# A change to a kernel

A Trainium2 kernel in raw Bass. Each change is traced through the code before it is run; then its result is given, and at the end why.

## The inputs

From the reference program:

~~~python
D_MODEL = 1024
BATCH = 1
SEQ = 1024
DEPTH = 1
N_META = 16
GRID_W = 64
HEAD_DIM = 64
N_Q_HEADS = 8
N_KV_HEADS = 2
GQA_GROUP = N_Q_HEADS // N_KV_HEADS
ATTN_WIDTH = N_Q_HEADS * HEAD_DIM
KV_WIDTH = N_KV_HEADS * HEAD_DIM
FOURIER_GROUPS = 8
FOURIER_GROUP_DIM = 64
FOURIER_WIDTH = FOURIER_GROUPS * FOURIER_GROUP_DIM
MIX_WIDTH = FOURIER_WIDTH + ATTN_WIDTH
IN_WIDTH = 2 * FOURIER_WIDTH + ATTN_WIDTH + 2 * KV_WIDTH + ATTN_WIDTH
SPLIT_POINTS = (FOURIER_WIDTH, 2 * FOURIER_WIDTH, 2 * FOURIER_WIDTH + ATTN_WIDTH,
                2 * FOURIER_WIDTH + ATTN_WIDTH + KV_WIDTH,
                2 * FOURIER_WIDTH + ATTN_WIDTH + 2 * KV_WIDTH)
Q_BLOCK = 128
ROPE_THETA = 10000.0
AXIS_ROT_DIM = HEAD_DIM // 2
AXIS_N_FREQ = AXIS_ROT_DIM // 2
EPS = 1e-6
ATT_HEADS = 8
ATT_WIDTH = ATT_HEADS * HEAD_DIM
CONV_GROUPS = 8
CONV_WIDTH = D_MODEL - ATT_WIDTH
CONV_K = 3
FFN_CONV_K = 3
D_FF = 2816
RMS_EPS = 1e-6
_drawn_inputs = setup_inputs
def setup_inputs(seed=0):
    out = dict(first_inputs(seed))
    for name, value in second_inputs(seed + 1).items():
        if name != "x":
            out[name + "_2"] = value
    return out
def setup_inputs(seed=0):
    import zlib
    import numpy as np
    out = dict(_drawn_inputs(seed))
    spreads = {}
    factors = {'b_fmix': 4.271, 'q_norm_g': 8.0, 'k_norm_g': 8.0}
    for name, (base, spread) in spreads.items():
        noise = np.random.default_rng([zlib.crc32(name.encode()), seed]).standard_normal(out[name].shape)
        drawn = base * np.exp(spread * noise) if base else spread * noise
        out[name] = __import__('jax').numpy.asarray(drawn.astype(out[name].dtype))
    for name, factor in factors.items():
        out[name] = (out[name] * factor).astype(out[name].dtype)
    return out
~~~

## The kernel

This version passes the check below. Parts that the changes do not touch are left out, as marked.

~~~python
from contextlib import ExitStack
import concourse.bass as bass
import numpy as np
from concourse import mybir
F32 = mybir.dt.float32
F32R = mybir.dt.float32r
ALU = mybir.AluOpType
ACT = mybir.ActivationFunctionType
AX = mybir.AxisListType.X
P = 128
D = 1024
KT = D // P
N_TOK = 1024
TT = N_TOK // P
META = 16
POS = N_TOK + META
# ... lines 17 to 21 left out
FW = 512
# ... lines 23 to 35 left out
FT = FF // P
# ... lines 37 to 62 left out
C_FIN = 0
# ... lines 64 to 70 left out
C_MIX = C_V2 + 4
C_BR = C_MIX + 9 + len(BESIDE)
C_OUT2 = C_BR + KT
C_UP = C_OUT2 + 8
C_DOWN = C_UP + 2 * FT
C_END = C_DOWN + 2 * FT
# ... lines 77 to 154 left out
    return out
PASSES = conv_passes()
def tm_signals():
    groups = []
    for h in range(2):
        groups += [(4, C_DFT + 2 * h + 1), (4, C_DFT + 2 * h + 2), (8, None)]
    groups += [(KTILES, C_KV + 2), (TT, C_Q + 4), (TT, C_OUT + 4), (TT, C_OUT + 8), (TT, C_V2 + 4),
               (TT, C_OUT2 + 4), (TT, C_OUT2 + 8)]
    out, count = [], 0
    for units, used in groups:
        for u in range(units):
            if used is not None and u == units - 1:
                out.append(("w_used", used))
            else:
# ... lines 169 to 174 stand in the diff
v_chain a_chain rs_ss rs_y consts vec_zero vec_in vec_t vec_done rope_in cw_zero cw_in cw_mm cw_hi cw_done
fi_mm fi_free rest_zero fold_sum ft_mm fc_hi fc_rest fc_lo tm_hi tail_in tail_hi tail_done ch_a
gate_sig gate3_half gate3_sig gate_half gate3_stored gate_out gate_stored f_gate_last vv_set
pr_sq pr_rope pr_t pr_hi pr_done kv_khh kv_kll kv_vhi vv_meta kdup
sc_half sc_mm sc_max sc_exp pt_mm pt_zero pt_hi pt_lo pt_meta av_mm ag_in0 ag_in1 o_inv o_bank o_out o_hi o_lo
mf_in mf_hi mf_done op_in0 op_in1 gains_in x1_out x1_stored
causal_in causal_set st_a st_v z_mm z_l z_e z_w wt_mm wt_hi wt_lo av2_mm at_hi at_out ones_set vh_hi vh_set
# ... lines 182 to 188 stand in the diff
    with ctx:
        S = {name: ctx.enter_context(nc.semaphore(name)) for name in SEMS}
        TM = tm_signals()
        base = (nc.sbuf_base + 63) // 64 * 64
        def at(name, shape, first, dt=F32):
            size = int(np.prod(shape[1:]))
            assert first + size <= TOP, (name, first + size, TOP)
            return nc.alloc_sbuf_tensor_at(name, shape, dt, offset=base + 4 * first)
        TOP = (nc.sbuf_top - base) // 4
        WS = at("w_staging", [P, 2, SLOT], 0)
        WR = at("w_ring", [P, 4, 2, SLOT], 2 * SLOT, F32R)
        c0 = 10 * SLOT
        IDENT = at("ident", [P, P], c0)
        VEC = at("vectors", [P, 3, VROWS], c0 + 128)
# ... lines 203 to 217 left out
        R1 = A0
# ... lines 219 to 221 left out
        for block_uses, first in (((N_A1,), R2 + 9216), ((N_A2, N_A4), R2 + 10240)):
            xn = at(f"xn{block_uses[0]}", [P, 2, D], first)
            for use in block_uses:
                XN[use] = xn
        GB = at("gain", [P, D], R2 + 12288)
        GROW = at("gain_rows", [KT, P], c1)
        GCOL = at("gain_columns", [P, KT], c1 + P)
        XALL = at("x_tiles", [P, KTILES, D], R2)
        FC = at("f_in", [P, 2, 2, 4, FW], R2, F32R)
# ... lines 231 to 239 left out
        JUNK0 = at("junk0", [P, D], R2 + 20224)
# ... lines 241 to 243 left out
        CHA = at("channel_a", [P, 2, HALF], R1 + 16640)
        FT1 = at("f_out", [P, 4, N_TOK], R2 + 15824)
        A1 = at("u", [P, 2, KT, POS], R1, F32R)
# ... lines 247 to 251 left out
        GE = at("gate_e", [P, 2, N_TOK], R2 + 3584)
        KV = at("k_v", [P, KTILES, PAIR], R2 + 5632)
        QS = at("q_stack", [P, HEADS, N_TOK], R2, F32R)
# ... lines 255 to 263 left out
        GE2 = at("gate_e2", [P, 2, N_TOK], T0 + 2088)
# ... lines 265 to 268 left out
        PT = at("probs_t", [P, 2, TT, 4 * P], R1, F32R)
        PTM = at("probs_t_meta", [P, 4 * P], T0 + 4648, F32R)
        GE3 = at("gate_e3", [P, N_TOK], T0 + 5168)
        MIXA = at("mixed_a", [P, 2, 4, N_TOK], R1 + 9216, F32R)
        MFR = at("mixed_f_raw", [P, 4, N_TOK], R2)
        MIXF = at("mixed_f", [P, 2, 4, N_TOK], R1, F32R)
        H = at("h", [P, TT, D], R2)
        XR = at("x_again", [P, 2, FW], R2 + 13312)
        GF = at("final_gain", [P, D], R2 + 14336)
        JUNK = at("junk", [P, D], R2 + 15360)
        A2 = at("h2", [P, 2, KT, N_TOK], R1, F32R)
        B = R1 + 16384
        QS2 = [at(f"q2_stack{i}", [P, N_TOK], B + 1024 * i, F32R) for i in range(2)]
        KHH2 = [at(f"k2_hi_hi{i}", [P, N_TOK], B + 2048 + 1024 * i, F32R) for i in range(2)]
        KLL2 = [at(f"k2_lo_lo{i}", [P, N_TOK], B + 4096 + 1024 * i, F32R) for i in range(2)]
        ZL = at("softplus_part", [P, 2, N_TOK], B + 6144)
        ZS = at("softplus", [P, 3, N_TOK], B + 8192)
# ... lines 286 to 290 left out
        PROD = at("cc_cx", [P, N_TOK + 2], c1)
        CY = at("conv_y", [P, N_TOK], c1 + 1032)
        CAUSALR = at("causal_raw", [P, P], c1 + 2056)
        ONE = at("one", [P, 2], c0 + 416)
        CTR = at("conv_raw", [P, 4, N_TOK], B)
        CTC = (at("conv_hi", [P, 4, N_TOK], B + 4096, F32R), at("conv_lo", [P, 4, N_TOK], B, F32R))
        ATR = at("att_raw", [P, 4, N_TOK], B + 17408)
        ATC = (at("att_hi", [P, 4, N_TOK], B + 8192, F32R), at("att_lo", [P, 4, N_TOK], B + 17408, F32R))
        GLD = at("merge_gates", [P, 2, 2, N_TOK], B + 12288)
        MT = at("merged", [P, 2, N_TOK], c1)
        MR = at("merged_split", [P, 2, KT, N_TOK], R1, F32R)
        Y = at("mix_out", [P, TT, D], R2)
        GP = at("post_gain", [P, D], R2 + 13312)
        JUNK2 = at("junk2", [P, D], R2 + 14336)
        XRR = at("x1_again", [P, 2, D], R2 + 15360)
        SIDE = at("w_side", [P, 2, 2, SLOT], R2 + 17408, F32R)
# ... lines 307 to 313 stand in the diff
        GL = at("last_gain", [P, D], R1 + 10240)
        JUNK3 = at("junk3", [P, D], R1 + 11264)
        PB = ctx.enter_context(nc.psum_tensor("psum", [P, 8, 512], F32))
        def pair(d):
            return PB[:, 2 * d:2 * d + 2, :].rearrange("p b n -> p (b n)")
        def pair_tiles(d):
            return PB[:, 2 * d:2 * d + 2, :].rearrange("p b (k n) -> p (b k) n", n=P)
        def tm_bank(n):
            return 4 + (n + 2 + (n >= T_Q)) % 4
        def turned_k(u):
            return PB[0:DH, u % 2, 0:PAIR].rearrange("p (g n) -> p g n", n=P)
        def slot(c):
            return WR[:, c % 4, 0, :], WR[:, c % 4, 1, :]
        def plain(r):
            return r.bitcast(F32)
# ... lines 329 to 335 left out
        def down_ready(eng, half, t):
            if t < 3:
                eng.wait_ge(S["dn_mm"], 3 * half + t + 1)
            else:
                eng.wait_ge(S["w_used"], C_DOWN + FT * (half + 1))
# ... lines 341 to 351 left out
        def mix_ready(eng, u, h):
            if h:
                eng.wait_ge(S["w_used"], C_MIX + u + 1)
# ... lines 355 to 366 left out
        for name, shape in (("gates", (2, D, N_TOK)), ("att", (512, N_TOK)), ("conv", (512, N_TOK))):
# ... lines 368 to 384 left out
        def _(sp):
# ... lines 386 to 389 left out
            for n, c in enumerate(ORDER):
# ... lines 391 to 411 left out
                for first, src in parts:
                    size = int(np.prod(src.shape[1:]))
                    dst = WS[:, n % 2, first:first + size]
                    if len(src.shape) == 3:
                        dst = dst.rearrange("p (k n) -> p k n", k=src.shape[1])
                    sp.dma_start(dst, src).then_inc(S[f"w_staged{n % 2}"], 16)
# ... lines 418 to 420 left out
            with sp.Fori(1, FT) as j:
# ... lines 422 to 426 left out
            for half in range(2):
                with sp.Fori(0, FT // 2) as j:
                    for s in range(2):
                        sp.wait_ge(S["w_split"], j * 2 + (C_DOWN + FT * half + s - 1))
# ... lines 431 to 433 left out
        def _(pool):
            def split(c, s, hi, lo, width, staged, free):
                pool.wait_ge(S[f"w_staged{s}"], staged)
                if free is not None:
                    pool.wait_ge(S["w_used"], free)
# ... lines 439 to 442 left out
                pool.tensor_tensor(lo[:, 0:width], WS[:, s, 0:width], plain(hi[:, 0:width]),
                                   ALU.subtract).then_inc(S["w_split"], 1)
# ... lines 445 to 453 left out
            pool.memset(plain(VV[:, TT, :, :]), 0.0).then_inc(S["vv_set"], 1)
            pool.memset(plain(VV[:, 0:TT, :, DH:2 * DH]), 1.0).then_inc(S["vv_set"], 1)
            pool.wait_ge(S["vv_set"], 2)
            pool.memset(plain(VV[0:META, TT, :, DH:2 * DH]), 1.0).then_inc(S["vv_set"], 1)
            pool.memset(plain(VV[META_LO:META_LO + META, TT, :, DH:2 * DH]), 1.0).then_inc(S["vv_set"], 1)
            pool.wait_ge(S["vv_set"], 4)
            def run(c_from, c_to, parts):
                whole = (c_to - c_from) // 4 * 4
                if whole:
                    with pool.Fori(0, whole // 4) as i:
# ... lines 464 to 481 left out
            def gated_lo(p):
                row, col, buf = pair_place(p)
                pool.wait_ge(S["o_hi"], p + 1)
                pool.tensor_tensor(MIXA[row, 1, p // 8, col], OT[row, buf, :], plain(MIXA[row, 0, p // 8, col]),
                                   ALU.subtract).then_inc(S["o_lo"], 1)
            pool.wait_ge(S["pr_t"], KTILES + TT)
            pool.memset(plain(PTM[:, :]), 0.0).then_inc(S["pt_zero"], 1)
            pool.wait_ge(S["pt_zero"], 1)
            for i in range(STEPS):
# ... lines 491 to 496 left out
                pool.tensor_scalar(PTM[META_VLO:META_VLO + META, t], plain(PTM[0:META, t]), 1.0, 0.0,
# ... lines 498 to 526 left out
        def _(pe):
# ... lines 528 to 532 left out
            def three(dst, sh, sl, mh, ml, first, last):
                pe.matmul(dst, sh, mh, start=first, stop=False)
                pe.matmul(dst, sh, ml, start=False, stop=False)
                return pe.matmul(dst, sl, mh, start=False, stop=last)
# ... lines 537 to 544 left out
            def tm_units(t0, units, c0, chunks, ncols, stat, before=None, after=None, follows=False, lead=1,
                         paired=True):
                def part(u, j):
# ... lines 548 to 556 left out
                    for q in range(WCH // ncols):
                        k = j * (WCH // ncols) + q
                        sh, sl = stat(u, k)
                        ins = three(PB[0:sh.shape[1], tm_bank(n), 0:ncols], sh, sl, mh[:, q * ncols:(q + 1) * ncols],
                                    ml[:, q * ncols:(q + 1) * ncols], k == 0, k == KT - 1)
                    if u == units - 1:
                        ins.then_inc(S["w_used"], 1)
# ... lines 564 to 584 left out
            def fm_unit(c, mov, banks, between=None, halves=range(2)):
                pe.wait_ge(S["w_split"], c + 1)
                sh, sl = slot(c)
                for h in halves:
                    for k in range(KT):
                        mh, ml = mov(k, h)
                        ins = three(PB[:, 2 * banks + h, :], sh[:, P * k:P * k + P], sl[:, P * k:P * k + P],
                                    mh, ml, k == 0, k == KT - 1)
                        if h == 1 and k == KT - 1:
                            ins.then_inc(S["w_used"], 1)
# ... lines 595 to 601 left out
            def fin_unit(n):
# ... lines 603 to 609 left out
                sh, sl = slot(C_FIN + f)
                for k in range(KT):
                    mh, ml = (A1[:, x, k, HALF * c:HALF * (c + 1)] for x in range(2))
                    ins = three(fin_bank(n), sh[:, P * k:P * k + P], sl[:, P * k:P * k + P], mh, ml, k == 0, k == KT - 1)
                ins.then_inc(S["w_used" if c == 3 else "fi_mm"], 1)
# ... lines 615 to 658 left out
            for h in range(2):
                for kind in range(2):
# ... lines 661 to 663 left out
                    for ct in range(4):
# ... lines 665 to 672 left out
                        for i in range(4):
                            sh, sl = (FC[:, x, kind, i, P * ct:P * ct + P] for x in range(2))
                            vh, vl = (v[:, HALF * i:HALF * (i + 1)] for v in (mh, ml))
                            three(dst, sh, sl, vh, vl, i == 0, False)
                        ins = pe.matmul(dst, FCT[0:REST_ROWS, kind, P * ct:P * ct + P], TAIL[0:REST_ROWS, 2 * h + kind, :],
                                        start=False, stop=True)
                        ins.then_inc(S["w_used"] if ct == 3 else S["tm_mm"], 1)
# ... lines 680 to 690 left out
            def kv_unit(u):
                rows = tokens_of(u)[1]
                pe.wait_ge(S["tm_free"], T_KV + u - 3)
                for j in range(2):
# ... lines 695 to 697 left out
                    for q in range(4):
                        sh, sl = a1_stat(u, 4 * j + q)
                        ins = three(PB[0:rows, tm_bank(T_KV + u), 0:PAIR], sh, sl, mh[:, PAIR * q:PAIR * (q + 1)], ml[:, PAIR * q:PAIR * (q + 1)],
                                    j == 0 and q == 0, j == 1 and q == 3)
                    if u == KTILES - 1:
                        ins.then_inc(S["w_used"], 1)
# ... lines 704 to 833 left out
            def mix(count):
                nonlocal at_unit, at_matmul
                for _ in range(count):
# ... lines 837 to 843 left out
                    sh, sl = slot(C_MIX + at_unit)
                    mh, ml = a2_half(k, h)
                    ins = pe.matmul(mix_bank(h), (sl if x == 2 else sh)[:, P * k:P * k + P], ml if x == 1 else mh,
                                    start=m == 0, stop=m == UNIT // 2 - 1)
                    if m == UNIT // 2 - 1:
                        ins.then_inc(S["w_used" if h else "mix_half"], 1)
# ... lines 850 to 913 left out
            def branch(f, br):
# ... lines 915 to 929 left out
                sh, sl = slot(C_BR + f)
                for h in range(2):
                    for k in range(4):
# ... lines 933 to 935 left out
                        ins = three(PB[:, 2 * bank + h, :], sh[:, P * q:P * q + P], sl[:, P * q:P * q + P],
                                    m[0][:, k, FW * h:FW * (h + 1)], m[1][:, k, FW * h:FW * (h + 1)], k == 0, k == 3)
                ins.then_inc(S["w_used" if br else "br_mm"], 1)
# ... lines 939 to 951 left out
            def up_half(s, h, beside=False):
                for k in range(KT):
                    sh, sl = (SIDE[:, s, 0, :], SIDE[:, s, 1, :]) if beside else slot(C_UP + s)
                    ins = three(PB[:, 2 * ((s + 2) % 4) + h, :], sh[:, P * k:P * k + P],
                                sl[:, P * k:P * k + P], A4[:, 0, k, FW * h:FW * (h + 1)],
                                A4[:, 1, k, FW * h:FW * (h + 1)], k == 0, k == KT - 1)
                if h:
                    ins.then_inc(S["w_used"], 1)
                elif s == 3:
                    ins.then_inc(S["up_half"], 1)
            for s in range(2):
# ... lines 963 to 965 left out
                up_half(s, 0, True)
# ... lines 967 to 969 left out
            for s in range(2):
                up_half(s, 1, True)
            for s in range(2, 4):
                pe.wait_ge(S["w_split"], C_UP + s + 1)
                up_half(s, 0)
                up_half(s, 1)
            with pe.Fori(1, FT // 2) as i:
                for s in range(4):
                    pe.wait_ge(S["w_split"], i * 4 + (C_UP + s + 1))
                    pe.wait_ge(S["fm_free"], i * 4 + (U_UP + s - 3))
                    up_half(s, 0)
                    up_half(s, 1)
            for half in range(2):
                def down(j, s, first=False):
                    c = C_DOWN + FT * half
                    pe.wait_ge(S["w_split"], j + (c + 1))
                    pe.wait_ge(S["dn_lo"], j + (FT * half + 1))
                    r = (c + s) % 4
                    for t in ((2, 3, 0, 1) if first and not half else range(4)):
                        if first and not half:
# ... lines 990 to 1004 stand in the diff
                for t in range(4):
                    for s in range(FT - 4, FT):
                        if t == 0:
                            pe.wait_ge(S["w_split"], c + s + 1)
                            pe.wait_ge(S["dn_lo"], FT * half + s + 1)
                        r = (c + s) % 4
                        sh, sl = (FSL[:, s - FT + 4, x, P * t:P * t + P] for x in range(2))
                        for g in range(2):
                            ins = three(PB[:, 2 * t + g, :], sh, sl, WR[:, r, 0, FW * g:FW * (g + 1)],
                                        WR[:, r, 1, FW * g:FW * (g + 1)], False, s == FT - 1)
                        if t == 3:
                            ins.then_inc(S["w_used"], 1)
                        elif s == FT - 1:
                            ins.then_inc(S["dn_mm"], 1)
        @block.scalar
        def _(act):
# ... lines 1021 to 1040 left out
            def guess_pair(s):
                if s == 0 or s == TT:
                    guess(P, s if s == 0 else 7 + s, 1, 1.0 / D, False)
                elif s < TT:
                    guess(P, s, 2, 1.0 / D, False, 7)
# ... lines 1046 to 1057 left out
            def first_guess(group):
                guess(tokens_of(group[0])[1], group[0], len(group), 1.0 / D, False)
            def first_hi(t):
# ... lines 1061 to 1063 left out
                act.activation(A1[:, 0, :, first:first + rows], pair_tiles(n % 2)[:, :, 0:rows],
                               ACT.Copy).then_inc(S["nt_hi"], 1)
            def fin_out(n):
                f, c = FIN[n]
                if c == 3:
                    act.wait_ge(S["w_used"], C_FIN + f + 1)
                else:
                    act.wait_ge(S["fi_mm"], n + 1)
                act.activation(FRAW[:, f, HALF * c:HALF * (c + 1)], fin_bank(n), ACT.Copy).then_inc(S["fi_free"], 1)
            def folded_hi(f):
                cols = slice(P * f, P * f + P)
                for h in range(2):
                    act.wait_ge(S["ft_mm"], 3 * f + h + 1)
                    act.activation(FC[:, 0, h, :, cols], PB[:, h, :].rearrange("p (i n) -> p i n", n=P),
                                   ACT.Copy).then_inc(S["fc_hi"], 1)
# ... lines 1079 to 1081 left out
                act.activation(FCT[0:REST, :, cols], rest, ACT.Copy).then_inc(S["fc_hi"], 1)
                act.activation(FCT[REST_HI:REST_HI + REST, :, cols], rest, ACT.Copy).then_inc(S["fc_rest"], 1)
# ... lines 1084 to 1115 left out
            for i in range(2):
                act.activation(CW[:, 0, i, :, :], PB[:, i, :].rearrange("p (j n) -> p j n", j=4),
                               ACT.Copy).then_inc(S["cw_hi"], 1)
            act.wait_ge(S["tail_in"], 16)
            act.activation(TAIL[:, :, :], TAILR[:, :, :], ACT.Copy).then_inc(S["tail_hi"], 1)
# ... lines 1121 to 1125 left out
            for h in range(2):
                for m in range(8):
# ... lines 1128 to 1133 left out
                    act.activation(DE[:, m // 4, 0, m % 4, :], PB[:, tm_bank(n), 0:HALF], ACT.Copy).then_inc(S["tm_hi"], 1)
# ... lines 1135 to 1141 left out
            def kv_copy(u):
                rows = tokens_of(u)[1]
                ready(T_KV + u)
                act.activation(KV[0:rows, u, :], PB[0:rows, tm_bank(T_KV + u), 0:PAIR], ACT.Copy).then_inc(S["tm_free"], 1)
# ... lines 1146 to 1151 left out
            def k_hi(u):
                first, rows = tokens_of(u)
                act.wait_ge(S["pr_t"], u + 1)
                for x in range(2):
                    act.activation(KHH[DH * x:DH * x + DH, :, first:first + rows],
                                   turned_k(u)[:, :, 0:rows], ACT.Copy).then_inc(S["kv_khh"], 1)
            act.wait_ge(S["tm_free"], T_KV)
            for u in range(KTILES):
# ... lines 1160 to 1164 left out
                act.activation(VV[0:rows, u, :, 0:DH], KV[0:rows, u, P:2 * P].rearrange("p (g d) -> p g d", g=KV_HEADS),
                               ACT.Copy).then_inc(S["kv_vhi"], 1)
                if u == TT:
                    act.activation(VV[META_LO:META_LO + META, TT, :, 0:DH],
                                   KV[0:META, TT, P:2 * P].rearrange("p (g d) -> p g d", g=KV_HEADS),
                                   ACT.Copy).then_inc(S["vv_meta"], 1)
# ... lines 1171 to 1175 left out
            for f in range(4):
                act.wait_ge(S["w_used"], C_FGATE + f + 1)
                if f >= 2:
                    act.wait_ge(S["gate_out"], f - 1)
                act.activation(GE[:, f % 2, :], pair(F_GATE_PAIRS[f]), ACT.Sigmoid).then_inc(S["gate_sig"], 1)
# ... lines 1181 to 1186 left out
            def q_hi(u):
                act.wait_ge(S["pr_t"], KTILES + u + 1)
                act.activation(QS[0:DH, :, P * u:P * u + P], pair_tiles(u % 2)[0:DH, :, :], ACT.Copy).then_inc(S["pr_hi"], 1)
# ... lines 1190 to 1199 left out
            def a_gate(f):
                act.wait_ge(S["w_used"], C_AGATE + f + 1)
                if f >= 2:
                    act.wait_ge(S["gate_stored"], 64 if f == 2 else 96)
                act.activation(GE2[:, f % 2, :], pair(A_GATE_PAIRS[f]), ACT.Sigmoid).then_inc(S["gate_sig"], 1)
            def a_gate_half(h):
                if h:
                    act.wait_ge(S["w_used"], C_AGATE + 4)
# ... lines 1208 to 1233 left out
            def probs_hi(i, groups=range(3)):
# ... lines 1235 to 1237 left out
                for g in groups:
                    n = 3 * i + g
                    act.wait_ge(S["pt_mm"], n + 1)
                    if g == 2:
                        act.activation(PTM[0:META, P * t:P * t + P], PB[0:META, 5, 0:P], ACT.Copy).then_inc(S["pt_hi"], 1)
                    else:
                        act.activation(PT[:, 0, 4 * g:4 * g + 4, P * t:P * t + P],
                                       PB[:, 3 + g, :].rearrange("p (k n) -> p k n", n=P), ACT.Copy).then_inc(S["pt_hi"], 1)
# ... lines 1246 to 1252 left out
            def attended_hi(p):
                row, col, buf = pair_place(p)
                act.wait_ge(S["o_out"], p + 1)
                act.activation(MIXA[row, 0, p // 8, col], OT[row, buf, :], ACT.Copy).then_inc(S["o_hi"], 1)
                if p % 2 and p // 2 + 2 < 2 * HEADS:
                    load_a_gate(p // 2 + 2)
            for i in range(HEADS * TT):
                if i == 1:
                    a_gate_half(0)
                if i == 2:
                    act.wait_ge(S["w_used"], C_OUT)
# ... lines 1264 to 1292 left out
            for f in range(4):
                act.activation(MIXF[:, 0, f, :], MFR[:, f, :], ACT.Copy).then_inc(S["mf_hi"], 1)
# ... lines 1295 to 1308 left out
            def hi_of_tile(n, dst, t):
                act.wait_ge(S["nt_mm"], n + 1)
                act.activation(dst[:, 0, :, P * t:P * t + P], pair_tiles(n % 2), ACT.Copy).then_inc(S["nt_hi"], 1)
            def value_copy(u):
                ready(T_V2 + u)
                act.activation(VR[:, u, :], PB[:, tm_bank(T_V2 + u), :], ACT.Copy).then_inc(S["tm_free"], 1)
# ... lines 1315 to 1335 left out
            act.activation(CAUSAL[:, :], CAUSALR[:, :], ACT.Copy).then_inc(S["causal_set"], 1)
            act.activation(IDR[:, :], IDENT[:, :], ACT.Copy).then_inc(S["causal_set"], 1)
            act.wait_ge(S["x1_stored"], 16 * TT)
            act.wait_ge(S["nt_free"], N_A4)
            def stack_hi(u, h):
                kind, cols = MIX[u][0], slice(FW * h, FW * h + FW)
                mix_ready(act, u, h)
                for x in range(2):
                    r = DH * x
                    if kind == "q":
                        act.activation(QS2[x][r:r + DH, cols], mix_bank(h)[r:r + DH, :], ACT.Copy,
                                       scale=DH ** -0.5).then_inc(S["st_a"], 1)
                    else:
                        for q in (r, DH - r):
                            act.activation(KHH2[x][q:q + DH, cols], mix_bank(h)[r:r + DH, :],
                                           ACT.Copy).then_inc(S["st_a"], 1)
            def values_hi(pair_of_heads, x):
# ... lines 1353 to 1355 left out
                act.activation(VH[:, :, x, 0, :], VR[:, :, first:first + DH], ACT.Copy).then_inc(S["vh_hi"], 1)
            def soft_part(i):
# ... lines 1358 to 1362 left out
                link(act.activation(b, pair(i % 2)[:, 0:n], ACT.Abs))
# ... lines 1364 to 1371 left out
            def weights_hi(i, g):
# ... lines 1373 to 1380 left out
                act.activation(WT[:, 0, 4 * g:4 * g + w, P * (t % 2):P * (t % 2) + P],
                               PB[:, 4, 0:P * w].rearrange("p (k n) -> p k n", n=P), ACT.Copy).then_inc(S["wt_hi"], 1)
# ... lines 1383 to 1390 left out
            def evacuate(place):
                for u, h in DONE.get(place, ()):
# ... lines 1393 to 1395 left out
                    elif kind == "cc":
# ... lines 1397 to 1399 left out
                        act.activation(PROD[:, 2 + FW * h:2 + FW * h + FW], mix_bank(h), ACT.Copy).then_inc(S["mix_a"], 1)
                    elif kind in ("ga", "gc"):
# ... lines 1402 to 1407 left out
                        act.activation(GT[:, n % 2, :], mix_bank(h), ACT.Copy).then_inc(S["mix_a"], 1)
# ... lines 1409 to 1424 left out
            def split_hi(raw, hi, f, loaded, value, done):
                act.wait_ge(S[loaded], value)
                act.activation(hi[:, f, :], raw[:, f, :], ACT.Copy).then_inc(S[done], 1)
# ... lines 1428 to 1475 left out
            for f in range(KT):
# ... lines 1477 to 1482 left out
                act.activation(MR[:, 0, f, :], MT[:, 0, :], ACT.Copy).then_inc(S["mr_hi"], 1)
            act.wait_ge(S["w_used"], C_OUT2)
# ... lines 1485 to 1487 left out
            def mix_out(m):
# ... lines 1489 to 1491 left out
                act.activation(Y[:, u, FW * c:FW * c + FW], PB[:, tm_bank(n), :], ACT.Copy).then_inc(S["tm_free"], 1)
# ... lines 1493 to 1515 left out
            act.wait_ge(S["x2_stored"], 16 * TT)
            act.wait_ge(S["nt_free"], N_A4 + TT)
            def up_steps(i, last):
                for s in range(4):
                    q, g = divmod(s, 2)
                    if last and s == 3:
                        act.wait_ge(S["up_half"], FT // 2)
                        mid_hi(0, 0, 0)
                        mid_hi(0, 1, 1)
                    act.wait_ge(S["w_used"], i * 4 + (C_UP + s + 1))
                    act.wait_ge(S["up_f"], i * 2 + (q + 1))
                    act.activation(UB[:, g, :], pair((s + 2) % 4), ACT.Copy,
                                   scale=VEC[:, 2, bass.ds(i * 2 + (q + FT * g), 1)]).then_inc(S["up_c"], 1)
                    if g:
# ... lines 1530 to 1542 stand in the diff
                act.activation(FSL[:, j - FT + 4, 0, :], FFT[:, j, FW * half:FW * half + FW], ACT.Copy).then_inc(S["dn_hi"], 1)
            with act.Fori(0, FT // 2 - 1) as i:
                up_steps(i, False)
            up_steps(FT // 2 - 1, True)
            def load_x2(m):
                act.dma_start(XF[:, m % 2, :], scratch["x2"][P * m:P * m + P, :]).then_inc(S[f"xf_in{m % 2}"], 16)
            def finish(half, s):
                if s < 4:
                    link(act.activation(JUNK3[:, :], Y2[:, s, :], ACT.Square, accum_out=SS[:, s:s + 1]))
                    guess(P, s, 1, 1.0 / D, False)
                if s:
                    m = 4 * half + s - 1
                    act.wait_ge(S["f_out"], m + 1)
                    act.dma_start(out[0, P * m:P * m + P, :], Y2[:, s - 1, :]).then_inc(S["f_stored"], 16)
                    if m + 2 < TT:
                        load_x2(m + 2)
            act.wait_ge(S["w_used"], C_DOWN)
            act.wait_ge(S["up_f"], FT + 1)
            load_tables()
# ... lines 1562 to 1584 stand in the diff
                down_ready(act, 1, t)
                link(act.activation(JUNK3[:, :], pair(t), ACT.Square, accum_out=SS[:, t:t + 1]))
                guess(P, t, 1, 1.0 / D, False)
                if t:
                    m = 4 + t - 1
                    act.wait_ge(S["f_out"], m + 1)
                    act.dma_start(out[0, P * m:P * m + P, :], Y2[:, t - 1, :]).then_inc(S["f_stored"], 16)
                    if m + 2 < TT:
                        load_x2(m + 2)
            for h in range(2):
                cols = slice(FW * h, FW * h + FW)
                act.wait_ge(S["f_out"], TT + h)
                act.dma_start(out[0, N_TOK - P:N_TOK, cols], Y2[:, 3, cols]).then_inc(S["f_stored"], 16)
            act.wait_ge(S["f_stored"], 16 * (TT + 1))
        @block.vector
        def _(v):
# ... lines 1601 to 1619 left out
            def refine_pair(s):
                if s == 0 or s == TT:
                    refine(P, s if s == 0 else 7 + s, 1, 1.0 / D, RX)
                elif s < TT:
                    refine(P, s, 2, 1.0 / D, RX, 7)
            def normalise(use, t, src, rstd, rows=P):
# ... lines 1626 to 1628 left out
                v.scalar_tensor_tensor(out=XN[use][0:rows, n % 2, :], in0=src, scalar=rstd, in1=GB[0:rows, :],
                                       op0=ALU.mult, op1=ALU.mult).then_inc(S["nt_xn"], 1)
            def lo_of_tile(n, dst, first, rows=P):
                v.wait_ge(S["nt_hi"], n - N_A1 + 1)
                v.tensor_tensor(dst[:, 1, :, first:first + rows], pair_tiles(n % 2)[:, :, 0:rows],
                                plain(dst[:, 0, :, first:first + rows]), ALU.subtract).then_inc(S["nt_free"], 1)
# ... lines 1635 to 1638 left out
            def first_refine(group):
                refine(tokens_of(group[0])[1], group[0], len(group), 1.0 / D, RX)
            def first_norm(t):
# ... lines 1642 to 1644 left out
                v.scalar_tensor_tensor(out=XN[N_A1][0:rows, n % 2, :], in0=XALL[0:rows, t, :], scalar=RX[0:rows, t:t + 1],
                                       in1=pair(3)[0:rows, :], op0=ALU.mult, op1=ALU.mult).then_inc(S["nt_xn"], 1)
            def first_lo(t):
                lo_of_tile(N_A1 + FIRST_TILES.index(t), A1, *tokens_of(t))
            def fold(f):
# ... lines 1650 to 1655 left out
                v.tensor_tensor(both[:, 1, 0:FOLD - 1], u[:, 1:FOLD], u[:, POS - 1:FOLD:-1],
                                ALU.subtract).then_inc(S["fold_sum"], 1)
            def folded_lo(f):
                cols = slice(P * f, P * f + P)
                for h in range(2):
                    v.wait_ge(S["fc_hi"], 3 * f + h + 1)
                    v.tensor_tensor(FC[:, 1, h, :, cols], PB[:, h, :].rearrange("p (i n) -> p i n", n=P),
                                    plain(FC[:, 0, h, :, cols]), ALU.subtract).then_inc(S["fc_lo"], 1)
                v.wait_ge(S["fc_hi"], 3 * f + 3)
                v.wait_ge(S["fc_rest"], f + 1)
                v.tensor_tensor(FCT[REST_LO:REST_LO + REST, :, cols], PB[0:REST, 2, 0:2 * P].rearrange("p (h n) -> p h n", n=P),
                                plain(FCT[0:REST, :, cols]), ALU.subtract).then_inc(S["fc_lo"], 1)
# ... lines 1668 to 1690 left out
            v.memset(plain(FCT[:, :, :]), 0.0).then_inc(S["rest_zero"], 1)
            v.wait_ge(S["vec_t"], 3)
            v.tensor_copy(VEC[:, :, :], PB[:, 7, 0:3 * VROWS].rearrange("p (i m) -> p i m", i=3)).then_inc(S["vec_done"], 1)
            for i in range(2):
                v.wait_ge(S["cw_hi"], i + 1)
                v.tensor_tensor(CW[:, 1, i, :, :], PB[:, i, :].rearrange("p (j n) -> p j n", j=4),
                                plain(CW[:, 0, i, :, :]), ALU.subtract).then_inc(S["cw_done"], 1)
            v.wait_ge(S["tail_hi"], 1)
            v.tensor_tensor(TAIL[REST_HI:REST_LO, :, :], TAILR[REST_HI:REST_LO, :, :], plain(TAIL[REST_HI:REST_LO, :, :]),
                            ALU.subtract).then_inc(S["tail_done"], 1)
# ... lines 1701 to 1719 left out
            for h in range(2):
                for m in range(8):
# ... lines 1722 to 1725 left out
                    v.tensor_tensor(DE[:, m // 4, 1, m % 4, :], PB[:, tm_bank(n), 0:HALF],
                                    plain(DE[:, m // 4, 0, m % 4, :]), ALU.subtract).then_inc(S["tm_free"], 1)
                skip = META - 1 if h == 0 else 0
                drop = 0 if h == 0 else 1
                for j in range(4):
# ... lines 1731 to 1734 left out
                    v.tensor_tensor(FT1[:, j, k0 + skip - META:k0 + HALF - META], CHA[:, j % 2, skip:HALF],
                                    PB[:, tm_bank(n + 1), skip:HALF], ALU.subtract).then_inc(S["tm_free"], 1)
# ... lines 1737 to 1744 left out
            def rotate_rest(n, m, q, t, rows, nh, src, YN, YC, YS, RQ):
# ... lines 1746 to 1749 left out
                ins = v.tensor_tensor(heads(YN[0:rows, 0:w]), heads(src[0:rows, 0:w]),
# ... lines 1751 to 1766 left out
            def k_lo(u):
                first, rows = tokens_of(u)
                v.wait_ge(S["kv_khh"], 2 * u + 2)
                for x in range(2):
                    v.tensor_tensor(KLL[DH * x:DH * x + DH, :, first:first + rows], turned_k(u)[:, :, 0:rows],
                                    plain(KHH[0:DH, :, first:first + rows]), ALU.subtract).then_inc(S["kv_kll"], 1)
            for u in range(KTILES):
# ... lines 1774 to 1777 left out
                mark(v.tensor_tensor(v_lo,
                                     KV[0:rows, u, P:2 * P].rearrange("p (g d) -> p g d", g=KV_HEADS),
                                     plain(VV[0:rows, u, :, 0:DH]), ALU.subtract))
# ... lines 1781 to 1786 left out
            for b in (KHH, KLL):
                v.tensor_copy(b[:, :, POS:KEYS], plain(b[:, :, 0:KEYS - POS])).then_inc(S["kdup"], 1)
            for f in range(4):
                e = GE[:, f % 2, :]
                v.wait_ge(S["gate_sig"], f + 1)
                v.tensor_tensor(e, pair(F_GATE_PAIRS[f]), e, ALU.mult).then_inc(S["fm_free"], 1)
# ... lines 1793 to 1795 left out
            def q_lo(u):
                cols = slice(P * u, P * u + P)
                v.wait_ge(S["pr_hi"], u + 1)
                v.tensor_tensor(QS[DH:P, :, cols], pair_tiles(u % 2)[0:DH, :, :], plain(QS[0:DH, :, cols]),
                                ALU.subtract).then_inc(S["pr_done"], 1)
# ... lines 1801 to 1806 left out
            def a_gate(f):
                e = GE2[:, f % 2, :]
                v.wait_ge(S["gate_sig"], 4 + f + 1)
                v.tensor_tensor(e, pair(A_GATE_PAIRS[f]), e, ALU.mult).then_inc(S["fm_free"], 1)
# ... lines 1811 to 1818 left out
            def probs_lo(i, groups=range(3)):
                t = i % 4
                for g in groups:
                    v.wait_ge(S["pt_hi"], 3 * i + g + 1)
                    if g == 2:
                        v.tensor_tensor(PTM[META_LO:META_ROWS, P * t:P * t + P], PB[0:META, 5, 0:P],
                                        plain(PTM[0:META, P * t:P * t + P]), ALU.subtract).then_inc(S["pt_lo"], 1)
                    else:
                        kts = slice(4 * g, 4 * g + 4)
                        v.tensor_tensor(PT[:, 1, kts, P * t:P * t + P], PB[:, 3 + g, :].rearrange("p (k n) -> p k n", n=P),
                                        plain(PT[:, 0, kts, P * t:P * t + P]), ALU.subtract).then_inc(S["pt_lo"], 1)
# ... lines 1830 to 1858 left out
            for f in range(4):
                v.wait_ge(S["mf_hi"], f + 1)
                v.tensor_tensor(MIXF[:, 1, f, :], MFR[:, f, :], plain(MIXF[:, 0, f, :]), ALU.subtract).then_inc(S["mf_done"], 1)
# ... lines 1862 to 1885 left out
            def values_lo(pair_of_heads, x):
                first = P * pair_of_heads + DH * x
                v.wait_ge(S["vh_hi"], 2 * pair_of_heads + x + 1)
                v.tensor_tensor(VH[:, :, x, 1, :], VR[:, :, first:first + DH], plain(VH[:, :, x, 0, :]),
                                ALU.subtract).then_inc(S["vh_set"], 1)
            def stack_lo(u, h):
# ... lines 1892 to 1894 left out
                for x in range(2):
                    r = DH * x
                    if kind == "q":
                        v.scalar_tensor_tensor(out=QS2[x][DH - r:P - r, cols], in0=mix_bank(h)[r:r + DH, :],
                                               scalar=DH ** -0.5, in1=plain(QS2[x][r:r + DH, cols]),
                                               op0=ALU.mult, op1=ALU.subtract).then_inc(S["st_v"], 1)
                    else:
                        for q in (r, DH - r):
                            v.tensor_tensor(KLL2[x][q:q + DH, cols], mix_bank(h)[r:r + DH, :],
                                            plain(KHH2[x][r:r + DH, cols]), ALU.subtract).then_inc(S["st_v"], 1)
            def exponent(i):
                n = P * (stick_tile(i) + 1)
                z, l, s = pair(i % 2)[:, 0:n], ZL[:, i % 2, 0:n], ZS[:, i % 3, 0:n]
# ... lines 1908 to 1913 left out
                v.tensor_tensor(s, z, l, ALU.subtract).then_inc(S["z_e"], 1)
            def weights_lo(i, g):
# ... lines 1916 to 1922 left out
                v.tensor_tensor(WT[:, 1, 4 * g:4 * g + w, cols], PB[:, 4, 0:P * w].rearrange("p (k n) -> p k n", n=P),
                                plain(WT[:, 0, 4 * g:4 * g + w, cols]), ALU.subtract).then_inc(S["wt_lo"], 1)
# ... lines 1925 to 1990 left out
            for f in range(4):
                v.wait_ge(S["ct_hi"], f + 1)
                v.tensor_tensor(CTC[1][:, f, :], CTR[:, f, :], plain(CTC[0][:, f, :]), ALU.subtract).then_inc(S["ct_done"], 1)
            for f in range(4):
                v.wait_ge(S["as_hi"], f + 1)
                v.tensor_tensor(ATC[1][:, f, :], ATR[:, f, :], plain(ATC[0][:, f, :]), ALU.subtract).then_inc(S["as_done"], 1)
            for f in range(KT):
                v.wait_ge(S["gl_sig"], f + 1)
                v.wait_ge(S["br_mm"], f + 1)
                v.tensor_tensor(MT[:, 1, :], pair(branch_pair(f, 0)), GLD[:, f % 2, 1, :], ALU.mult).then_inc(S["mg_free"], 1)
                v.wait_ge(S["w_used"], C_BR + f + 1)
                if f:
                    v.wait_ge(S["mr_done"], f)
                v.tensor_tensor(MT[:, 0, :], pair(branch_pair(f, 1)), GLD[:, f % 2, 0, :], ALU.mult).then_inc(S["mg_free"], 1)
# ... lines 2005 to 2007 left out
                v.tensor_tensor(MR[:, 1, f, :], MT[:, 0, :], plain(MR[:, 0, f, :]), ALU.subtract).then_inc(S["mr_done"], 1)
# ... lines 2009 to 2021 left out
            v.sem_inc(S["up_f"], 1)
            def up_steps(i, last):
                for s in range(4):
                    q, g = divmod(s, 2)
                    if last and s == 3:
                        mid_lo(0, 0, 0)
                        mid_lo(0, 1, 1)
                    up = pair((s + 2) % 4)
                    w1, w0 = (VEC[:, x, bass.ds(i * 2 + (q + FT * g), 1)] for x in (1, 0))
                    v.wait_ge(S["up_c"], i * 4 + (s + 1))
                    v.scalar_tensor_tensor(out=UB[:, g, 1:N_TOK], in0=up[:, 0:N_TOK - 1], scalar=w1,
                                           in1=UB[:, g, 1:N_TOK], op0=ALU.mult, op1=ALU.add).then_inc(S["up_s"], 1)
                    v.wait_ge(S["up_s"], i * 4 + (s + 1))
                    v.scalar_tensor_tensor(out=UB[:, g, 2:N_TOK], in0=up[:, 0:N_TOK - 2], scalar=w0,
                                           in1=UB[:, g, 2:N_TOK], op0=ALU.mult, op1=ALU.add).then_inc(S["fm_free"], 1)
                    if g:
                        v.wait_ge(S["up_g"], i * 2 + (q + 1))
                        v.tensor_tensor(FFT[:, bass.ds(i * 2 + q, 1), :].rearrange("p a n -> p (a n)"), UB[:, 0, :],
                                        UB[:, 1, :], ALU.mult).then_inc(S["up_f"], 1)
            def mid_lo(half, j, s):
# ... lines 2042 to 2048 stand in the diff
            def finish(half, s):
                m = 4 * half + s
                refine(P, s, 1, 1.0 / D, RSTD)
                link(v.scalar_tensor_tensor(out=Y2[:, s, :], in0=Y2[:, s, :], scalar=RSTD[:, s:s + 1],
                                            in1=GL[:, :], op0=ALU.mult, op1=ALU.mult))
                v.wait_ge(S[f"xf_in{m % 2}"], 16 * (m // 2 + 1))
                v.tensor_tensor(Y2[:, s, :], Y2[:, s, :], XF[:, m % 2, :], ALU.add).then_inc(S["f_out"], 1)
            def last_lo(half, j):
                v.wait_ge(S["dn_hi"], FT * half + j + 1)
                v.tensor_tensor(FSL[:, j - FT + 4, 1, :], FFT[:, j, FW * half:FW * half + FW],
# ... lines 2059 to 2078 stand in the diff
            for t in range(4):
                m = 4 + t
                refine(P, t, 1, 1.0 / D, RSTD)
                for h in range(2 if t == 3 else 1):
                    cols = slice(FW * h, FW * h + FW) if t == 3 else slice(0, D)
                    link(v.scalar_tensor_tensor(out=Y2[:, t, cols], in0=pair(t)[:, cols], scalar=RSTD[:, t:t + 1],
                                                in1=GL[:, cols], op0=ALU.mult, op1=ALU.mult))
                    if h == 0:
                        v.wait_ge(S[f"xf_in{m % 2}"], 16 * (m // 2 + 1))
                    v.tensor_tensor(Y2[:, t, cols], Y2[:, t, cols], XF[:, m % 2, cols], ALU.add).then_inc(S["f_out"], 1)
def weight_chunks(a, const):
    def token_major(w, first, n, order=None):
        per = WCH // n
        v = w.rearrange("(k p) n -> p k n", p=P)
# ... lines 2093 to 2112 left out
def constants():
# ... lines 2114 to 2117 left out
    j = np.arange(N_TOK)
    row, col = j // grid - (N_TOK // grid) // 2, j % grid - grid // 2
# ... lines 2120 to 2149 left out
_SCRATCH = {"mixed_f": (512, N_TOK), "a_gate": (512, N_TOK), "x1": (N_TOK, D), "merged": (2 * P, N_TOK), "x2": (N_TOK, D)}
def kernel(**inputs):
# ... lines 2152 to 2164 left out
    out = nc.dram_tensor("out_0", (1, N_TOK, D), F32, kind="ExternalOutput").ap()
# ... lines 2166 to 2168 left out
~~~

## The check

Each version is built for the chip and then run in the instruction-level simulator with its race detector on. The run must end, and the outputs must be finite and agree with the reference within bounds. A version can fail by a data race, a semaphore race, a deadlock, NaN or inf, wrong values, a read of memory that it has not written, or a refusal by the build. The simulator fills memory that was never written with NaN and refuses most reads of bytes that still belong to an earlier tile.

## Change 1, to the kernel above

~~~diff
--- before.py
+++ after.py
@@ -169,6 +169,7 @@
                 count += 1
                 out.append(("tm_mm", count))
     return out
+DOWN_LOOPS = (FT - 6) // 4
 SEMS = """
 x_in0 x_in1 x_in2 x_in3 x_in4 x_in5 x_in6 x_in7 x_in8
 zero_set w_staged0 w_staged1 w_hi w_split w_used tm_mm tm_free fm_free nt_xn nt_mm nt_hi nt_free
@@ -182,7 +183,7 @@
 mix_half mix_a mix_v cv_pad cv_y cv_st at_st0 at_st1 g_st0 g_st1 ct_in ct_hi ct_done as_in as_hi as_done
 gl_in0 gl_in1 gl_sig br_mm mg_free mg_t mr_hi mr_done
 gains2_in xr_in0 xr_in1 x2_out x2_stored
-dn_mm up_half up_c up_s up_g up_f dn_hi dn_lo dn_ya dn_yv gains3_in xf_in0 xf_in1 f_out f_stored
+dn_mm up_half up_c up_s up_g up_f dn_hi dn_lo dn_ya gains3_in xf_in0 xf_in1 f_out f_stored
 """.split()
 def two_block_kernel(nc, a, const, scratch, out):
     ctx = ExitStack()
@@ -307,7 +308,7 @@
         UB = at("up_buf", [P, 2, N_TOK], c1)
         A4 = at("ffn_in", [P, 2, KT, N_TOK], R1, F32R)
         FFT = at("ffn_mid", [P, FT, N_TOK], TOP - FT * N_TOK)
-        FS = at("ffn_split", [P, 2, 2, N_TOK], R1, F32R)[:, :, :, 0:FW]
+        FS = at("ffn_split", [P, 2, 2, 2, FW], R1, F32R)
         FSL = at("ffn_split_last", [P, 4, 2, FW], R1 + 12288, F32R)
         Y2 = at("ffn_out", [P, 4, D], R1 + 4096)
         XF = at("x2_again", [P, 2, D], R1 + 8192)
@@ -990,15 +991,14 @@
                             pe.wait_ge(S["fm_free"], U_UP + 2 * FT - 3 + (t + 2) % 4)
                         elif first:
                             pe.wait_ge(S["dn_ya"], t + 1)
-                            pe.wait_ge(S["dn_yv"], t + 1)
-                        sh, sl = (FS[:, s % 2, x, P * t:P * t + P] for x in range(2))
+                        sh, sl = (FS[:, s % 2, x, s % 4 // 2, P * t:P * t + P] for x in range(2))
                         for g in range(2):
                             ins = three(PB[:, 2 * t + g, :], sh, sl, WR[:, r, 0, FW * g:FW * (g + 1)],
                                         WR[:, r, 1, FW * g:FW * (g + 1)], first, False)
                     ins.then_inc(S["w_used"], 1)
                 down(0, 0, first=True)
                 down(1, 1)
-                with pe.Fori(0, (FT - 4) // 4) as i:
+                with pe.Fori(0, DOWN_LOOPS) as i:
                     for s in range(2, 6):
                         down(i * 4 + s, s)
                 c = C_DOWN + FT * half
@@ -1530,13 +1530,13 @@
                         act.wait_ge(S["fm_free"], i * 4 + (U_UP + s + 1))
                         act.activation(UB[:, 1, :], UB[:, 1, :], ACT.Gelu_apprx_tanh).then_inc(S["up_g"], 1)
             def mid_hi(half, j, s):
-                if not isinstance(j, int):
-                    act.wait_ge(S["w_used"], j + (C_DOWN + FT * half - 1))
+                if not isinstance(j, int) or j >= 4:
+                    act.wait_ge(S["w_used"], j + (C_DOWN + FT * half - 3))
                 elif half:
-                    act.wait_ge(S["w_used"], C_DOWN + FT - 4 + j - 1)
+                    act.wait_ge(S["w_used"], C_DOWN + FT - 4)
                 src = FFT[:, j, FW * half:FW * half + FW] if isinstance(j, int) else \
                     FFT[:, bass.ds(j, 1), FW * half:FW * half + FW].rearrange("p a n -> p (a n)")
-                act.activation(FS[:, s, 0, :], src, ACT.Copy).then_inc(S["dn_hi"], 1)
+                act.activation(FS[:, s % 2, 0, s // 2, :], src, ACT.Copy).then_inc(S["dn_hi"], 1)
             def last_hi(half, j):
                 if half:
                     act.wait_ge(S["w_used"], C_DOWN + FT)
@@ -1562,23 +1562,24 @@
             act.dma_start(GL[:, :], a["norm_ffn_post_2"][0, :].partition_broadcast(P)).then_inc(S["gains3_in"], 16)
             load_x2(0)
             load_x2(1)
-            with act.Fori(1, FT // 2 - 2) as i:
-                for s in range(2):
-                    mid_hi(0, i * 2 + s, s)
+            with act.Fori(0, DOWN_LOOPS) as i:
+                for s in range(2, 6):
+                    mid_hi(0, i * 4 + s, s % 4)
             for j in range(FT - 4, FT):
                 last_hi(0, j)
-            mid_hi(1, 0, 0)
-            mid_hi(1, 1, 1)
+            for s in range(4):
+                mid_hi(1, s, s)
             for t in range(4):
                 down_ready(act, 0, t)
-                act.activation(Y2[:, t, 0:FW], PB[:, 2 * t, :], ACT.Copy).then_inc(S["dn_ya"], 1)
+                act.activation(Y2[:, t, :], pair(t), ACT.Copy).then_inc(S["dn_ya"], 1)
                 act.wait_ge(S["dn_ya"], t + 1)
-                act.wait_ge(S["dn_yv"], t + 1)
                 finish(0, t)
             finish(0, 4)
-            with act.Fori(1, FT // 2 - 2) as i:
-                for s in range(2):
-                    mid_hi(1, i * 2 + s, s)
+            for s in range(4, 6):
+                mid_hi(1, s, s % 4)
+            with act.Fori(1, DOWN_LOOPS) as i:
+                for s in range(2, 6):
+                    mid_hi(1, i * 4 + s, s % 4)
             for j in range(FT - 4, FT):
                 last_hi(1, j)
             for t in range(4):
@@ -2042,7 +2043,7 @@
                 v.wait_ge(S["dn_hi"], j + (FT * half + 1))
                 src = FFT[:, j, FW * half:FW * half + FW] if isinstance(j, int) else \
                     FFT[:, bass.ds(j, 1), FW * half:FW * half + FW].rearrange("p a n -> p (a n)")
-                v.tensor_tensor(FS[:, s, 1, :], src, plain(FS[:, s, 0, :]), ALU.subtract).then_inc(S["dn_lo"], 1)
+                v.tensor_tensor(FS[:, s % 2, 1, s // 2, :], src, plain(FS[:, s % 2, 0, s // 2, :]), ALU.subtract).then_inc(S["dn_lo"], 1)
             with v.Fori(0, FT // 2 - 1) as i:
                 up_steps(i, False)
             up_steps(FT // 2 - 1, True)
@@ -2059,20 +2060,20 @@
                                 plain(FSL[:, j - FT + 4, 0, :]), ALU.subtract).then_inc(S["dn_lo"], 1)
             v.wait_ge(S["gains3_in"], 16)
             v.wait_ge(S["up_f"], FT + 1)
-            with v.Fori(1, FT // 2 - 2) as i:
-                for s in range(2):
-                    mid_lo(0, i * 2 + s, s)
+            with v.Fori(0, DOWN_LOOPS) as i:
+                for s in range(2, 6):
+                    mid_lo(0, i * 4 + s, s % 4)
             for j in range(FT - 4, FT):
                 last_lo(0, j)
-            mid_lo(1, 0, 0)
-            mid_lo(1, 1, 1)
+            for s in range(4):
+                mid_lo(1, s, s)
             for t in range(4):
-                down_ready(v, 0, t)
-                v.tensor_copy(Y2[:, t, FW:D], PB[:, 2 * t + 1, :]).then_inc(S["dn_yv"], 1)
                 finish(0, t)
-            with v.Fori(1, FT // 2 - 2) as i:
-                for s in range(2):
-                    mid_lo(1, i * 2 + s, s)
+            for s in range(4, 6):
+                mid_lo(1, s, s % 4)
+            with v.Fori(1, DOWN_LOOPS) as i:
+                for s in range(2, 6):
+                    mid_lo(1, i * 4 + s, s % 4)
             for j in range(FT - 4, FT):
                 last_lo(1, j)
             v.wait_ge(S["f_stored"], 64)
~~~

### Trace

1. Hunks in order.
 - `DOWN_LOOPS = (FT - 6) // 4` is a new constant.
 - `dn_yv` leaves SEMS.
 - `FS` becomes `[P, 2, 2, 2, FW]` at R1, F32R, indexed (s%2, hi/lo, s//2, column). There are four split slots instead of two.
 - PE `down` drops the `dn_yv` wait and reads `FS[:, s % 2, x, s % 4 // 2, ...]`. Its loop runs `DOWN_LOOPS` times.
 - `mid_hi` changes its `w_used` waits and its target slot.
 - Scalar body: the half 0 loop steps by four, `mid_hi(1, 0..3)` runs early, one copy of `pair(t)` fills Y2, and the half 1 tail is `mid_hi(1, 4..5)` plus `Fori(1, DOWN_LOOPS)`.
 - `mid_lo` changes its slot. The vector body mirrors the scalar one and loses `down_ready(v, 0, t)` and its `tensor_copy`.

2. Counts. The width is 2816, so FT = 22 and DOWN_LOOPS = 16 // 4 = 4. The old PE bound was (22-4)//4 = 4, so it is unchanged. `Fori` excludes its end: the old `Fori(1, 9)` with i*2+s gave units 2 to 17, and units 18 to 21 go to FSL. The new `Fori(0, 4)` with s 2..5 gives 2..5, 6..9, 10..13, 14..17. In half 1, `mid_hi(1, 0..3)`, then 4 and 5, then `Fori(1, 4)` give 0..3, 4..5, 6..9, 10..13, 14..17. Every unit appears once and in order on both engines, so `dn_hi` and `dn_lo` reach 22*half + j + 1 after unit j, as `mid_lo` and `down` expect.

3. Space. Old FS spanned 2*2*1024 = 4096 floats and new FS spans 2*2*2*512 = 4096, that is R1..R1+4096. Y2 begins at R1+4096, XF at R1+8192, GL at R1+10240, JUNK3 at R1+11264 and FSL at R1+12288. No overlap among them.

4. Do writer and reader name the same slot?
 - Writers use s%4: s=2 gives (0, x, 1), s=3 (1, x, 1), s=4 becomes 0 and gives (0, x, 0), s=5 gives (1, x, 0).
 - PE uses s%2 and (s%4)//2: s=2 gives (0,1), s=3 (1,1), s=4 (0,0), s=5 (1,0).
 - Units 0 and 1 give (0,0) and (1,0) on both sides.
 
 Since j = 4i+s, j%4 equals s%4 in every trip, and the literal calls `mid_hi(1, s, s % 4)` for 4 and 5 give 0 and 1. Slots agree.

5. The new slots lie over A4. `A4[:, 0, k, :]` occupies R1+1024k. Slots 0 and 1 take columns 0..511 of blocks k=0..3; slots 2 and 3 take columns 512..1023, which PE still reads in `up_half(s, 1)`. Could slot 2 be written too early? Inside `up_steps` only `mid_hi(0, 0, 0)` and `mid_hi(0, 1, 1)` run, behind `up_half` >= 11, and both stay in columns 0..511: slot 0 at offsets 0 and 1024, slot 1 at 2048 and 3072, exactly the old bytes. The first write to slot 2 follows `act.wait_ge(S["w_used"], C_DOWN)`, which counts all 44 up units with their h=1 matmuls. The vector's lo writes follow through `dn_hi`. That line closes the question.

6. Reuse in half 0. The wait is `j + (C_DOWN - 3)`. j=2 waits for C_DOWN-1 and j=3 for C_DOWN, both already met, on fresh slots. j=4 reuses slot 0 and waits for C_DOWN+1, the increment ending unit 0. Middle trip, j=10: waits C_DOWN+7, the end of unit 6, same slot. Last, j=17: waits C_DOWN+14, the end of unit 13. A PE unit itself waited for `dn_lo` >= j+1, so the vector's read of the old hi half is ordered before the overwrite too. PE matmuls complete in program order, as the Trainium skill's TensorE page states, so an increment on a unit's last matmul covers that unit's earlier reads.

7. Reuse across halves. `mid_hi(1, 0..3)` takes the `elif half` branch and waits for C_DOWN+18, the end of unit 17. Slots 0..3 last held units 16, 17, 14 and 15, all finished. PE is then in the FSL part, which reads no FS. `mid_hi(1, 4, 0)` has an integer j >= 4, so it waits 4 + C_DOWN + 22 - 3 = C_DOWN+23, the end of half 1 unit 0; j=5 waits C_DOWN+24. For a register j, `not isinstance(j, int)` short-circuits before `j >= 4`. In `Fori(1, 4)`, j=6 waits C_DOWN+25 (unit 2), and j=17 waits C_DOWN+36, which is unit 13's end at C_DOWN+22+14. Correct.

8. The Y2 copy. The scalar engine reads `pair(t)`, both banks, into `Y2[:, t, :]`, 1024 fp32 elements to 1024. It reads PSUM and writes SBUF, as other activations on `pair(...)` do. `down_ready(act, 0, t)` waits `dn_mm` >= t+1, or C_DOWN+22 for t=3, after both g groups. PE then overwrites banks 2t and 2t+1 after `dn_ya` >= t+1. No vector read of those banks remains in half 0, so the dropped `dn_yv` wait protects nothing.

9. Removed vector waits. Block removed: `down_ready(v, 0, t)` and the copy. Vector `finish(0, t)` now touches Y2 first in the `scalar_tensor_tensor` after `refine`. Are scalar's Y2 writes ordered before it? Scalar waits `dn_ya` >= t+1, then issues the linked Square over all of `Y2[:, s, :]`, then `guess`. The bodies of `refine`, `guess` and `link` are left out; but before the change the vector already read and overwrote scalar's columns 0..511 with no other printed wait, so the same handoff now covers 512 more columns. This part rests on that handoff. The vector's overwrite of bytes read by the Square takes the same path.

10. Deadlock around the halves. Scalar reaches `mid_hi(1, 0)` after `last_hi(0, 21)`; it needs unit 17 on PE, which needs only earlier `dn_lo`. The vector makes `dn_lo` 23..26, then `finish(0, t)`. PE half 1 unit 0 takes each pair after `dn_ya` and runs units 0..3 on ready slots. Unit 4 needs `dn_lo` 27, hence `mid_hi(1, 4)`, after `finish(0, 4)`, which waits for `f_out` 4 from vector `finish(0, 3)`. That needs `xf_in1` >= 32, from `load_x2(3)` issued in scalar `finish(0, 2)`. None of these waits on PE unit 4. No cycle.

11. Remaining semaphores. `dn_ya`, `dn_hi` and `w_used` (in this part) each have one incrementing engine. `v.wait_ge(S["f_stored"], 64)` still guards Y2 in half 1. Weight ring indices `(c + s) % 4` and the staging loops are untouched. No printed line outside the hunks uses `dn_yv`; a left-out use cannot be checked.

12. Weighing. No fault was found. The riskiest access is the write of slots 2 and 3 over A4's second-half columns, closed by `act.wait_ge(S["w_used"], C_DOWN)`. Next is slot reuse at distance four, closed by the `- 3` wait. Values are computed from the same splits in the same accumulation order. The forecast is that the version should pass, with the small remaining risk in the unprinted helpers.

Verdict before the run: it passes the check (chance of passing: 93 in 100).

### Result

The version passed the check. It also gave the right result on a Trainium2 chip.

## Why change 1 passed

A near version failed with a data race:

~~~text
RaceCondition: Single-core race (core 0)
WRITE(ffn_split_155) without proper synchronization with prior op READ(ffn_in_153) which is PE instruction #9555, but this WRITE is only synchronized with PE instructions through #9552.
Prior Instruction I-10506 :  PE Matmult out=[dt.float32@psum_set+1536:[[4096, 128], [1, 512]]] in=[dt.float32r@ffn_in_153_set+512:[[16384, 128], [1, 512]], dt.float32r@w_ring_50_set+3120:[[8320, 128], [1, 128]]] start_tensor_calc=False stop_tensor_calc=False tile_size=(128, 128) tile_position=(0, 0) 
[cut]
~~~

From that version to this one:

~~~diff
--- before.py
+++ after.py
@@ -309,5 +309,5 @@
         A4 = at("ffn_in", [P, 2, KT, N_TOK], R1, F32R)
         FFT = at("ffn_mid", [P, FT, N_TOK], TOP - FT * N_TOK)
-        FS = at("ffn_split", [P, 4, 2, FW], R1, F32R)
+        FS = at("ffn_split", [P, 2, 2, 2, FW], R1, F32R)
         FSL = at("ffn_split_last", [P, 4, 2, FW], R1 + 12288, F32R)
         Y2 = at("ffn_out", [P, 4, D], R1 + 4096)
@@ -992,5 +992,5 @@
                         elif first:
                             pe.wait_ge(S["dn_ya"], t + 1)
-                        sh, sl = (FS[:, s % 4, x, P * t:P * t + P] for x in range(2))
+                        sh, sl = (FS[:, s % 2, x, s % 4 // 2, P * t:P * t + P] for x in range(2))
                         for g in range(2):
                             ins = three(PB[:, 2 * t + g, :], sh, sl, WR[:, r, 0, FW * g:FW * (g + 1)],
@@ -1537,5 +1537,5 @@
                 src = FFT[:, j, FW * half:FW * half + FW] if isinstance(j, int) else \
                     FFT[:, bass.ds(j, 1), FW * half:FW * half + FW].rearrange("p a n -> p (a n)")
-                act.activation(FS[:, s, 0, :], src, ACT.Copy).then_inc(S["dn_hi"], 1)
+                act.activation(FS[:, s % 2, 0, s // 2, :], src, ACT.Copy).then_inc(S["dn_hi"], 1)
             def last_hi(half, j):
                 if half:
@@ -2044,5 +2044,5 @@
                 src = FFT[:, j, FW * half:FW * half + FW] if isinstance(j, int) else \
                     FFT[:, bass.ds(j, 1), FW * half:FW * half + FW].rearrange("p a n -> p (a n)")
-                v.tensor_tensor(FS[:, s, 1, :], src, plain(FS[:, s, 0, :]), ALU.subtract).then_inc(S["dn_lo"], 1)
+                v.tensor_tensor(FS[:, s % 2, 1, s // 2, :], src, plain(FS[:, s % 2, 0, s // 2, :]), ALU.subtract).then_inc(S["dn_lo"], 1)
             with v.Fori(0, FT // 2 - 1) as i:
                 up_steps(i, False)
~~~

The easiest break is writing a split slot while PE still reads `A4`, since both start at R1. Scalar and vector fill slots 0 and 1 inside the last `up_steps`, after `act.wait_ge(S["up_half"], FT // 2)`. That wait covers only the first-half columns of up unit s = 3; `up_half(s, 1)` may still run. `FS = at("ffn_split", [P, 2, 2, 2, FW], R1, F32R)` keeps those slots at offsets 0, 1024, 2048 and 3072, each 512 long: columns 0..511 of k = 0..3. Slots 2 and 3 take columns 512..1023, first written after `act.wait_ge(S["w_used"], C_DOWN)`.

The near version's `[P, 4, 2, FW]` put the lo part of slot 0 at 512..1023. The message's read fits: `ffn_in_153_set+512` is hi, k = 0, second half; `psum_set+1536` is bank 3, so s = 3, h = 1. With start False and the lo weights, it is the third matmul of `three`: #9555, three past #9552, likely the `up_half` increment. The write is likely `mid_lo(0, 0, 0)`.

The deciding rule, that a write needs a wait covering every earlier read of its bytes by another engine, comes from the message; the addresses come from the code. The chip gave the right result too. The near version on a chip: not run.

The trace in hindsight. The forecast was right. Step 5 decided it: it placed slots 0 and 1 in columns 0..511, "exactly the old bytes", and closed slots 2 and 3 with the `C_DOWN` wait, which is the hazard the near version hit.

Step 10 is false in "which needs only earlier `dn_lo`": unit 17 on PE also waits with `pe.wait_ge(S["w_split"], j + (c + 1))`, that is for C_DOWN + 18. The conclusion stands, as the run ended.

Step 9 rested on the left-out bodies of `refine`, `guess` and `link`; the passing check settles that the simulator's race detector found the wider Y2 handoff ordered. Step 11 left a hidden `dn_yv` use open; the build and run found none.

To carry over. When a scratch buffer is given more slots over an operand still being read, compute each slot's offsets for both hi and lo parts, and check that the wait before its first write covers the reads of exactly those columns.
